# A change to a kernel

A Trainium2 kernel in raw Bass. Each change is traced through the code before it is run; then its result is given, and at the end why.

## The inputs

From the reference program:

~~~python
D_MODEL = 1024
BATCH = 1
SEQ = 256
DEPTH = 2
N_A = DEPTH // 2
PLE_DIM = 256
NORM_EPS = 1e-6
L2_EPS = 1e-6
GDN_QK_HEADS = 8
GDN_V_HEADS = 16
GDN_HEAD_DIM = 128
GDN_CONV = 4
GDN_CHUNK = 64
GDN_QK_W = GDN_QK_HEADS * GDN_HEAD_DIM
GDN_V_W = GDN_V_HEADS * GDN_HEAD_DIM
GDN_CONV_W = 2 * GDN_QK_W + GDN_V_W
GDN_IN_W = GDN_CONV_W + GDN_V_W + 2 * GDN_V_HEADS
NSA_HEADS = 16
NSA_GROUPS = 4
NSA_HEAD_DIM = 64
NSA_REP = NSA_HEADS // NSA_GROUPS
CMP_BLOCK = 32
CMP_STRIDE = 16
CMP_HIDDEN = 256
SEL_BLOCK = 64
SEL_TOPK = 16
WINDOW = 512
Q_BLOCK = 128
FORCED_SCORE = 1e4
NSA_Q_W = NSA_HEADS * NSA_HEAD_DIM
NSA_QG_W = NSA_Q_W + 3 * NSA_HEADS
NSA_KV_W = 6 * NSA_GROUPS * NSA_HEAD_DIM
FFN_HIDDEN = ((8 * D_MODEL + 3 * 256 - 1) // (3 * 256)) * 256
kernel_name = "yoco_gdn_nsa_hybrid"
_drawn_inputs = setup_inputs
def setup_inputs(seed: int = 0) -> dict:
    key = jax.random.key(seed)
    ks = jax.random.split(key, 24)
    f32 = jnp.float32
    n_b = DEPTH - N_A
    def nrm(k, shape, fan_in):
        return jax.random.normal(k, shape, f32) * (fan_in ** -0.5)
    def gain(k, shape):
        return 1.0 + 0.05 * jax.random.normal(k, shape, f32)
    dt = jnp.exp(jax.random.uniform(ks[10], (N_A, GDN_V_HEADS), f32, math.log(1e-3), math.log(1e-1)))
    return {
        "x": jax.random.normal(ks[0], (BATCH, SEQ, D_MODEL), f32),
        "p": jax.random.normal(ks[1], (DEPTH, BATCH, SEQ, PLE_DIM), f32),
        "mix_pre_norm": gain(ks[2], (DEPTH, D_MODEL)),
        "mix_post_norm": gain(ks[3], (DEPTH, D_MODEL)),
        "ffn_pre_norm": gain(ks[4], (DEPTH, D_MODEL)),
        "ffn_post_norm": gain(ks[5], (DEPTH, D_MODEL)),
        "gdn_w_in": nrm(ks[6], (N_A, D_MODEL, GDN_IN_W), D_MODEL),
        "gdn_conv_w": nrm(ks[7], (N_A, GDN_CONV, GDN_CONV_W), GDN_CONV),
        "gdn_a_log": jnp.log(jax.random.uniform(ks[8], (N_A, GDN_V_HEADS), f32, 1.0, 16.0)),
        "gdn_dt_bias": dt + jnp.log(-jnp.expm1(-dt)),
        "gdn_o_norm": gain(ks[9], (N_A, GDN_HEAD_DIM)),
        "gdn_w_out": nrm(ks[11], (N_A, GDN_V_W, D_MODEL), GDN_V_W),
        "kv_norm": gain(ks[12], (D_MODEL,)),
        "kv_w": nrm(ks[13], (D_MODEL, NSA_KV_W), D_MODEL),
        "cmp_pos": 0.1 * jax.random.normal(ks[14], (2, CMP_BLOCK, NSA_HEAD_DIM), f32),
        "cmp_w1": nrm(ks[15], (2, CMP_BLOCK * NSA_HEAD_DIM, CMP_HIDDEN), CMP_BLOCK * NSA_HEAD_DIM),
        "cmp_w2": nrm(ks[16], (2, CMP_HIDDEN, NSA_HEAD_DIM), CMP_HIDDEN),
        "nsa_w_qg": nrm(ks[17], (n_b, D_MODEL, NSA_QG_W), D_MODEL),
        "nsa_w_o": nrm(ks[18], (n_b, NSA_Q_W, D_MODEL), NSA_Q_W),
        "ffn_w_in": nrm(ks[19], (DEPTH, D_MODEL, 2 * FFN_HIDDEN), D_MODEL),
        "ffn_w_out": nrm(ks[20], (DEPTH, FFN_HIDDEN, D_MODEL), FFN_HIDDEN),
        "ple_w_in": nrm(ks[21], (DEPTH, PLE_DIM, D_MODEL), PLE_DIM),
        "ple_w_gate": nrm(ks[22], (DEPTH, D_MODEL, D_MODEL), D_MODEL),
    }
def setup_inputs(seed=0):
    import zlib
    import numpy as np
    out = dict(_drawn_inputs(seed))
    spreads = {}
    factors = {}
    for name, (base, spread) in spreads.items():
        noise = np.random.default_rng([zlib.crc32(name.encode()), seed]).standard_normal(out[name].shape)
        drawn = base * np.exp(spread * noise) if base else spread * noise
        out[name] = __import__('jax').numpy.asarray(drawn.astype(out[name].dtype))
    for name, factor in factors.items():
        out[name] = (out[name] * factor).astype(out[name].dtype)
    return out
~~~

## The kernel

This version passes the check below. Parts that the changes do not touch are left out, as marked.

~~~python
from contextlib import ExitStack
import concourse.bass as bass
from concourse import mybir
P = 128
T = 256
TT = T // P
DM = 1024
KD = DM // P
HK, HV, HD = 8, 16, 128
CONVW = (2 * HK + HV) * HD
FFN = 2816
KF = FFN // P
NH, NG, ND = 16, 4, 64
NR = NH // NG
NC = (T - 32) // 16 + 1
# ... lines 16 to 18 left out
NEG = -1e30
# ... lines 20 to 28 left out
AX = mybir.AxisListType.X
STAGES = [("qkv", 8, 1), ("z", 4, 1), ("gout", 4, 2), ("fin0", 11, 1), ("fout0", 8, 4),
          ("pin0", 1, 0), ("gate0", 2, 1),
          ("kv", 3, 1), ("q", 2, 1), ("wo", 2, 1), ("fin1", 11, 1), ("fout1", 8, 4),
# ... lines 33 to 35 left out
U0, B0 = {}, {}
_u = _b = 0
for _n, _p, _s in STAGES:
    U0[_n], B0[_n] = _u, _b
# ... lines 40 to 48 left out
def build(nc, x, p, mix_pre_norm, mix_post_norm, ffn_pre_norm, ffn_post_norm, gdn_w_in, gdn_conv_w, gdn_a_log,
          gdn_dt_bias, gdn_o_norm, gdn_w_out, kv_norm, kv_w, cmp_pos, cmp_w1, cmp_w2, nsa_w_qg, nsa_w_o,
          ffn_w_in, ffn_w_out, ple_w_in, ple_w_gate, out):
    with ExitStack() as ctx:
        def sb(name, shape, dt=F32):
            return ctx.enter_context(nc.sbuf_tensor(name, shape, dt))
        def sem(name):
            return ctx.enter_context(nc.semaphore(name))
# ... lines 57 to 59 left out
        xhi = sb("x_hi", [P, KD, T], F32R)
        xlo = sb("x_lo", [P, KD, T], F32R)
# ... lines 62 to 83 left out
        wgt = sb("w_gates", [P, KD, 3 * NH])
# ... lines 85 to 88 left out
        w2k = sb("w2k", [P, 2, 2, ND])
        w2v = sb("w2v", [P, 2, ND])
        ptok = sb("p_tok", [P, 2, TT, 256])
        gates = sb("gates", [P, TT, 3 * NH])
# ... lines 93 to 96 left out
        cmask = sb("cmp_mask", [P, TT, NC])
        rmask = sb("row_masks", [P, NR])
        hcol = sb("head_rstd_cols", [P, TT, 16])
        tcol = sb("table_cols", [P, 24])
        cst = sb("cmp_stats", [P, 3, TT * NH])
        hst = sb("head_stats", [P, 2, 3, 4])
# ... lines 103 to 146 left out
        kdup = ar(2, NG, T)
# ... lines 148 to 151 left out
        kcd = ar(60)
        vrep = ar(NG, ND)
        cb = ar(2, 2)
        hrep = ar(NG, 2, 60)
        cs = ar(TT, NH, NC)
        qT = scr[:, 0:8, :]
# ... lines 158 to 160 left out
        qf = ar(2, T)
        ar = views(gdn[:, 4096:12288])
        pct = ar(NG, T)
        kf = ar(2, T)
        vff = ar(2, TT, ND)
        pcf = ar(T)
        vz = ar(NR, ND)
        pts = ar(2, 2, 3, P)
        otok = scr[:, 0:8, :].rearrange("p (a b) t -> p a (b t)", a=TT)
        ps = ctx.enter_context(nc.psum_tensor("ps", [P, 8, 512], F32))
        def bank(b, *shape):
            n = 1
            for v in shape:
                n *= v
            v = ps[:, b, 0:n]
            names = "abcd"[:len(shape)]
            return v.rearrange(f"p ({' '.join(names)}) -> p {' '.join(names)}", **dict(zip(names, shape))) \
                if len(shape) > 1 else v
        def over(ap, axis, n):
            shape = list(ap.shape)
            shape.insert(axis, n)
            return ap.unsqueeze(axis).to_broadcast(shape)
        def gain(col, k):
            return vecs[:, col + k:col + k + 1]
        MIXPRE, MIXPOST, FFNPRE, FFNPOST, KVN, ONORM, POS = (0, 8), (16, 24), (32, 40), (48, 56), 64, 72, 96
        landed = [sem("landed0"), sem("landed1")]
        S = {}
        for name in ("tk_ps tk_sb wt_act wt_dve hi_done lo_done lo_pool unit_done bank_free x_in vec_in small_in cst_pool cst_dve xt_ps h_ready "
# ... lines 189 to 194 left out
                     "ablk_act ablk_dve hrep_sb pts_act pts_dve out_act w1_in hid_ps hb_sb hid_sb kc_ps kc_sb "
                     "gt_ps gt_dve gt_done cs_ps cs_dve cs_act pct_ps pct_sb fx_act fx_dve "
                     "sc_ps mx_dve p_act rl_dve pw_dve ptr_ps pts_sb av_ps ahi alo out_ps out_sb out_st").split():
            S[name] = sem(name)
        def block_copies(copy, v, done):
            for par in range(2):
                for e in range(2):
                    src = ckv[64 * e:64 * e + 64, v].rearrange("p t (n c r) -> p c t n r", c=8, r=2)[:, :, :, :, par]
                    dst = ablk[64 * par:64 * par + 64, v, :, 0:60].rearrange("p c (t e n) -> p c t e n", t=2, e=2)
                    for half in range(2):
                        for t in range(2):
                            last = copy(dst[:, 8 * half:8 * half + 8, t, e, :], src[:, :, t, half:half + NC], *cargs(v))
                        last.then_inc(done, 1)
            copy(ablk[:, v, :, 60], vecs[:, POS + 16 * v:POS + 16 * v + 16], *cargs(v)).then_inc(done, 1)
        def cargs(v):
            return (ACT.Copy,) if v == 0 else ()
# ... lines 211 to 220 left out
        def source(stage, i, q):
            cols = bass.ds(i * (2 * UW) + q * UW, UW)
            one = bass.ds(i * UW, UW)
            if stage == "qkv":
                return win[:, :, cols]
            if stage == "z":
                return win[:, :, bass.ds(i * (2 * UW) + (CONVW + q * UW), UW)]
            if stage == "gout":
                return wout[:, 8 * q:8 * q + 8, one]
            if stage[:3] == "fin":
                w = fin[int(stage[3])]
                return w[:, :, one] if q == 0 else w[:, :, bass.ds(i * UW + FFN, UW)]
# ... lines 233 to 237 left out
            return {"kv": wkv, "q": wqg, "wo": wwo}[stage][:, :, cols]
# ... lines 239 to 275 left out
        def _(pool):
# ... lines 277 to 299 left out
            sel(cmask[:, :, :], cmask[:, :, :], ALU.is_ge, NEG, -31, [[P, TT], [-16, NC]], 1)
# ... lines 301 to 308 left out
            sel(rmask[:, :], rmask[:, :], ALU.is_ge, 0.0, 0, [[-NC, NR]], 1)
            sel(rmask[:, :], rmask[:, :], ALU.is_ge, 0.0, NC - 1, [[NC, NR]], -1)
# ... lines 311 to 318 left out
            with pool.Fori(0, 4) as j:
                pool.wait_ge(S["ktok_ps"], j + 1)
                for c in range(2):
                    g.tensor_tensor(gtri[:, c], over(gdec[:, c, bass.ds(j * 4, 4)], 2, P), over(tri_le[:, :], 1, 4),
# ... lines 323 to 336 left out
        def _(pe):
            mm = nc.tensor.matmul
            def transpose(o, i):
                return nc.tensor.transpose(o, i, ident[:, :])
            def stage_unit(name, q, xh, xl, i, bank_wait=True, operand=None):
                pe.wait_ge(S["lo_done"], i * 2 + (U0[name] + q + 1))
                if name == "qkv" and not (isinstance(i, int) and i == 0):
                    pe.wait_ge(S["lo_pool"], i * 2 + (q - 1))
                if bank_wait:
                    pe.wait_ge(S["bank_free"], i * 2 + (B0[name] + q - 1))
                def products(tile, k, first, end):
                    o, col = bank(q, 2, T)[:, tile, :], k * UW + tile * P
                    mm(o, whi[:, q, col:col + P], xh(k), start=first, stop=False, skip_group_check=True)
                    mm(o, whi[:, q, col:col + P], xl(k), start=False, stop=False, skip_group_check=True)
                    return mm(o, wlo[:, q, col:col + P], xh(k), start=False, stop=end, skip_group_check=True)
                if operand is None:
                    for tile in range(2):
                        for k in range(KD):
                            last = products(tile, k, k == 0, k == KD - 1)
                else:
                    for k in range(KD):
                        operand(k)
                        for tile in range(2):
                            last = products(tile, k, k == 0 and tile == 0, k == KD - 1)
                last.then_inc(S["unit_done"], 1)
            def stage_pair(name, xh, xl, i, bank_wait=True):
                for q in range(2):
                    stage_unit(name, q, xh, xl, i, bank_wait)
            def values_unit(name, i):
                pe.wait_ge(S["lo_done"], i * 2 + (U0[name] + 2))
                pe.wait_ge(S["bank_free"], i * 2 + B0[name])
                for a in range(TT):
                    o = bank(1, TT, T)[:, a, :]
                    tok = slice(a * P, (a + 1) * P)
# ... lines 371 to 376 left out
            def keys_unit(name, i):
                pe.wait_ge(S["lo_done"], i * 2 + (U0[name] + 1))
                pe.wait_ge(S["bank_free"], i * 2 + (B0[name] - 1))
# ... lines 380 to 387 left out
            def x_hi(k):
                return xhi[:, k, :]
            def x_lo(k):
# ... lines 391 to 415 left out
            def accumulating(name, ks, operand, n):
                per = len(ks)
                for grp in range(4):
                    for q in range(per):
                        pe.wait_ge(S["lo_done"], U0[name] + grp * per + q + 1)
                        if q == 0:
                            pe.wait_ge(S["bank_free"], B0[name] + grp - 1)
# ... lines 423 to 438 left out
            def logit_rows(c0, n, b, hi_k, lo_k):
                o, cols = ps[0:n, b, 0:T], slice(c0, c0 + n)
# ... lines 441 to 461 left out
            stage_unit("qkv", 0, x_hi, x_lo, 0, False, operand=lambda k: pe.wait_ge(S["xlo_done"], k + 1))
            stats(0, cols=True)
            stage_unit("qkv", 1, x_hi, x_lo, 0, False)
            pe.wait_ge(S["wt_dve"], 2)
            pe.wait_ge(S["h_ready"], 4)
            logit_rows(0, 2 * HV, 4, x_hi, x_lo)
            stage_pair("qkv", x_hi, x_lo, 1)
            logit_cols(2 * HV, 4, 1, S["ba_ps"])
            def head_sums(src, ready, done):
                for s in range(8):
                    pe.wait_ge(ready, s + 1)
                    for hd in (2 * s, 2 * s + 1):
                        for a in range(TT):
                            last = mm(bank(2, TT, 16)[:, a, hd:hd + 1], src[:, hd, a * P:(a + 1) * P], ones[:, 0:1],
# ... lines 476 to 488 left out
            with pe.Fori(2, 5) as i:
                stage_pair("qkv", x_hi, x_lo, i)
            pe.wait_ge(S["root_done"], 1)
            head_sums(scr, S["l2_sq"], S["l2_ps"])
            with pe.Fori(5, PAIRS["qkv"]) as i:
                stage_pair("qkv", x_hi, x_lo, i)
# ... lines 495 to 502 left out
            with pe.Fori(0, 4) as j:
                pe.wait_ge(S["bank_free"], j * 2 + B0["z"])
                pe.wait_ge(S["oT_sb"], j * 2 + 1)
                pe.wait_ge(S["kqf_sb"], j * 2 + 2)
                for c in range(2):
                    tok = slice(c * P, (c + 1) * P)
# ... lines 509 to 612 left out
            pe.wait_ge(S["bank_free"], B0["gout"])
# ... lines 614 to 617 left out
            def ffn_and_ple(layer):
                n = 2 + 4 * layer
                fin_, fout_, pin_, gate_ = (f"{v}{layer}" for v in ("fin", "fout", "pin", "gate"))
                stage_unit(fin_, 0, x_hi, x_lo, 0, operand=lambda k: pe.wait_ge(S["xlo_done"], 8 * (1 + 4 * layer) + k + 1))
                stats(n)
                stage_unit(fin_, 1, x_hi, x_lo, 0)
                with pe.Fori(1, PAIRS[fin_]) as i:
                    stage_pair(fin_, x_hi, x_lo, i)
# ... lines 626 to 648 left out
                stage_unit(gate_, 0, x_hi, x_lo, 0, operand=lambda k: pe.wait_ge(S["xlo_done"], 8 * (2 + 4 * layer) + k + 1))
                stage_unit(gate_, 1, x_hi, x_lo, 0)
                stage_pair(gate_, x_hi, x_lo, 1)
            ffn_and_ple(0)
            stage_unit("kv", 0, bighi, biglo8, 0, operand=lambda k: pe.wait_ge(S["xlo_done"], 8 * 3 + k + 1))
            stats(4, cols=True)
            stage_unit("kv", 1, bighi, biglo8, 0)
# ... lines 656 to 662 left out
                for e in range(2):
                    for c in range(16):
                        last = mm(bank(4 + v, 2, 61)[:, e, :], pw1[:, v, c, e * P:(e + 1) * P], ablk[:, v, c, :],
                                  start=c == 0, stop=c == 15)
            last.then_inc(S["hid_ps"], 1)
            pe.wait_ge(S["xlo_done"], 8 * 5)
# ... lines 669 to 675 stand in the diff
            last.then_inc(S["kc_ps"], 1)
            pe.wait_ge(S["gt_dve"], 2)
            for gr in range(NG):
                for e in range(2):
# ... lines 680 to 700 stand in the diff
                    pe.wait_ge(S["fx_act"], gi * 2 + 2)
                if not skip:
                    pe.wait_ge(S["p_act"], gi * 8 + (2 * r - 2))
                s1, s0 = bank(2 + 2 * (r % 2), 2, T), bank(3 + 2 * (r % 2), 2, P)
                for b in range(2):
                    mm(s0[:, b, :], qf[half, r // 2, 0:P], kf[half, b, 0:P], start=b == 0, stop=False,
                       skip_group_check=True)
                mm(s0, identb[:, :], over(causb[:, :], 1, 2), start=False, stop=True, skip_group_check=True)
                for b in range(2):
                    mm(s1[:, b, :], qf[half, r // 2, P:T], kf[half, b, :], start=b == 0, stop=False,
# ... lines 711 to 716 stand in the diff
                    if not skip:
                        pe.wait_ge(S["pts_act"], gi * 8 + (2 * r + b - 1))
                    transpose(bank(6 + b, 3, P)[:, 0, :], pr0[:, r % 2, b, :])
                    for s in range(2):
                        last = transpose(bank(6 + b, 3, P)[:, 1 + s, :], pr1[:, r % 2, b, s * P:(s + 1) * P])
                    last.then_inc(S["ptr_ps"], 1)
            def output(gi, r, first):
# ... lines 724 to 728 left out
                o = ps[64 * (r % 2):64 * (r % 2) + 64, r // 2, 0:T]
# ... lines 730 to 736 left out
            def group(gi, first, last):
                scores(gi, 1, first)
                turned(gi, 0, first)
                if not first:
                    output(gi - 1, 3, False)
                for r in (2, 3):
                    scores(gi, r, False)
                    turned(gi, r - 1, False)
                    output(gi, r - 2, first)
                if not last:
# ... lines 747 to 753 stand in the diff
            group(NG - 1, False, True)
            output(NG - 1, 3, False)
            pe.wait_ge(S["alo"], 8)
            for i in range(2):
                for q in range(2):
                    stage_unit("wo", q, bighi, biglo8, i)
# ... lines 760 to 770 left out
        def _(act):
            A = nc.scalar.activation
            n_tbl = [0]
            def table(func):
                A(tcol[:, n_tbl[0]:n_tbl[0] + 1], epsc[:, 0:1], func)
                n_tbl[0] += 1
            def split(stage, q, i=0):
                u = i * 2 + (U0[stage] + q)
                n = unit_k(stage, q) * UW
                act.wait_ge(landed[q % 2], i * 16 + (8 * U0[stage] + 16 * (q // 2 + 1)))
                if not isinstance(u, int) or u >= 2:
                    act.wait_ge(S["unit_done"], u - 1)
                A(whi[:, q % 2, 0:n], raw[:, q % 2, 0:n], ACT.Copy).then_inc(S["hi_done"], 1)
# ... lines 784 to 802 left out
            def xsplit(dst, cols, e):
                for k in (2 * e, 2 * e + 1):
                    A(dst(k), h[:, k, :], ACT.Copy, scale=gain(cols, k)).then_inc(S["xhi_done"], 1)
            def xh(k):
# ... lines 807 to 809 left out
            def squares_of_y(b, e):
                act.wait_ge(S["bank_free"], b + 1)
# ... lines 812 to 817 left out
            for e in range(4):
                xsplit(xh, MIXPRE[0], e)
            split("qkv", 1)
            root(0, cols=True)
            def silu_qkv(i, q, square=False):
                act.wait_ge(S["conv_done"], i * 2 + (q + 1))
                tiles = bass.ds(i * 4 + 2 * q, 2)
# ... lines 825 to 834 left out
            A(wtok[:, 0, :, 0:2 * HV], wba[:, :, :], ACT.Copy).then_inc(S["wt_act"], 1)
            A(wtok[:, 0, :, 2 * HV:], wgt[:, :, :], ACT.Copy).then_inc(S["wt_act"], 1)
# ... lines 837 to 844 left out
            A(sm[2], sm[2], ACT.Exp, scale=-1.0).then_inc(S["ba_act"], 1)
            A(alog[:, :], alog[:, :], ACT.Exp).then_inc(S["ba_act"], 1)
            table(ACT.Silu)
# ... lines 848 to 862 left out
            A(einc, bank(7, 2, TT, HV)[:, 0], ACT.Exp).then_inc(S["cum_act"], 1)
            A(faft, bank(7, 2, TT, HV)[:, 1], ACT.Exp).then_inc(S["cum_act"], 1)
            A(epsc[:, 3:4], epsc[:, 0:1], ACT.Copy).then_inc(S["oT_sb"], 1)
            act.wait_ge(S["cum_act"], 2)
            act.wait_ge(S["silu_done"], 16)
            with act.Fori(0, 4) as j:
                act.wait_ge(S["l2_done"], j * 2 + 2)
                act.wait_ge(S["oT_sb"], j * 2 + 1)
                A(kqf[:, 0:2, :], qkvT[:, bass.ds(j * 2 + HK, 2), :], ACT.Copy).then_inc(S["kqf_sb"], 1)
                A(kqf[:, 2:4, :], qkvT[:, bass.ds(j * 2, 2), :], ACT.Copy).then_inc(S["kqf_sb"], 1)
                for c in range(2):
                    for part, dst in ((0, dQ), (1, dA)):
                        act.wait_ge(S["decay_ps"], j * 5 + (2 * c + part + 1))
                        A(dst[:, c], bank(2 + 2 * c + part, 4, P), ACT.Exp).then_inc(S["decay_sb"], 1)
                act.wait_ge(S["decay_ps"], j * 5 + 5)
                A(eq, bank(6, 4, P), ACT.Exp).then_inc(S["decay_sb"], 1)
                A(vf, qkvT[:, bass.ds(j * 4 + 2 * HK, 4), :], ACT.Copy).then_inc(S["vf_sb"], 1)
                act.wait_ge(S["ktok_ps"], j + 2)
                A(ktok, bank(7, 2, 2, P), ACT.Copy).then_inc(S["ktok_sb"], 1)
                for c in range(2):
                    act.wait_ge(S["vtok_ps"], j * 2 + (c + 1))
                    for e in range(4):
                        last = A(bv[:, c, e, :], bank(2 + 2 * c, 4, P)[:, e, :], ACT.Copy,
                                 scale=beta[:, c, bass.ds(j * 4 + e, 1)])
# ... lines 887 to 890 left out
                for e in range(4):
                    last = A(bv[:, 0, e, :], vn[:, 0, e, :], ACT.Copy, scale=faft[:, 0, bass.ds(j * 4 + e, 1)])
                last.then_inc(S["fv_sb"], 1)
                act.wait_ge(S["s_ps"], j + 1)
                A(Ss, bank(2, 4, P), ACT.Copy).then_inc(S["s_sb"], 1)
                for c in range(2):
                    act.wait_ge(S["o_ps"], j * 2 + (c + 1))
                    A(oT[:, bass.ds(j * 4, 4), c * P:(c + 1) * P], bank(3 + 2 * c, 4, P), ACT.Copy).then_inc(S["oT_sb"], 1)
# ... lines 899 to 903 left out
            act.wait_ge(S["bank_free"], B0["gout"])
# ... lines 905 to 907 left out
            for s in range(8):
# ... lines 909 to 911 left out
                A(big[:, 2 * s:2 * s + 2, :], oT[:, 2 * s:2 * s + 2, :], ACT.Copy).then_inc(S["ohi_done"], 1)
            def post_then_pre(n, m, cols, stage):
                root(n)
                split(stage, 1)
                for e in range(4):
                    act.wait_ge(S["h_ready"], 4 * m + e + 1)
                    xsplit(xh, cols, e)
                    squares_of_h(n + 1, m, e)
                root(n + 1)
            for gr in range(4):
                for q in range(2 if gr < 3 else 1):
                    split(*(("gout", q, gr + 1) if gr < 3 else ("fin0", q)))
                if gr == 3:
                    table(ACT.Sqrt)
                squares_of_y(B0["gout"] + gr, gr)
            post_then_pre(1, 1, FFNPRE[0], "fin0")
            def ffn_and_ple(layer, after):
                fin_, fout_, pin_, gate_ = (f"{v}{layer}" for v in ("fin", "fout", "pin", "gate"))
                def hidden(i):
                    act.wait_ge(S["bank_free"], i * 2 + (B0[fin_] + 1))
                    A(t1[:, 0], t0[:, 0], ACT.Silu).then_inc(S["sg_done"], 1)
                    act.wait_ge(S["hid_done"], i + (11 * layer + 1))
                    A(big[:, bass.ds(i * 2, 2), :], t2[:, 1], ACT.Copy).then_inc(S["fhi_done"], 1)
                table(ACT.Silu)
# ... lines 936 to 943 left out
                A(phl[:, 0:2, :], bank(3, 2, T), ACT.Copy).then_inc(S["phi_done"], 1)
                split(fout_, 2)
                split(fout_, 3)
                for gr in range(4):
                    for q in range(2):
                        if gr < 3:
                            split(fout_, q, 2 * gr + 2)
                        elif q == 0:
                            split(pin_, 0)
                    if gr == 3:
                        table(ACT.Sqrt)
                    squares_of_y(B0[fout_] + gr, gr)
                    if gr == 3:
                        split(pin_, 1)
                    if gr < 3:
                        for q in (2, 3):
                            split(fout_, q, 2 * gr + 2)
                root(3 + 4 * layer)
                split(gate_, 0)
                for e in range(4):
                    act.wait_ge(S["h_ready"], 4 * (2 + 3 * layer) + e + 1)
                    A(xhi[:, 2 * e:2 * e + 2, :], h[:, 2 * e:2 * e + 2, :], ACT.Copy).then_inc(S["xhi_done"], 2)
                table(ACT.Sigmoid)
# ... lines 967 to 971 left out
                for g in range(4):
                    act.wait_ge(S["unit_done"], U0[gate_] + g + 1)
                    if g >= 2:
                        act.wait_ge(S["bank_free"], B0[gate_] + g - 1)
# ... lines 976 to 987 left out
            for e in range(4):
                xsplit(xh, MIXPRE[1], e)
# ... lines 990 to 992 left out
            act.wait_ge(S["bank_free"], B0["kv"] + 1)
# ... lines 994 to 1000 left out
                for e in range(2):
                    A(hid[:, v, e, :], bank(4 + v, 2, 61)[:, e, 0:60], ACT.Silu, bias=cb[:, v, e:e + 1]).then_inc(S["hid_sb"], 1)
            split("q", 0, 1)
            split("q", 1, 1)
            split("wo", 0)
# ... lines 1006 to 1019 stand in the diff
                if not skip:
                    act.wait_ge(S["ptr_ps"], gi * 8 + (2 * r - 2))
                for b in range(2):
                    A(pr0[:, r % 2, b, :], s0[:, b, :], ACT.Exp, scale=ND ** -0.5, bias=hst[:, r % 2, 1, b:b + 1],
                      accum_out=hst[:, r % 2, 2, b:b + 1])
                    A(pr1[:, r % 2, b, :], s1[:, b, :], ACT.Exp, scale=ND ** -0.5, bias=hst[:, r % 2, 1, 2 + b:3 + b],
                      accum_out=hst[:, r % 2, 2, 2 + b:3 + b]).then_inc(S["p_act"], 1)
            def turned(gi, r, skip):
                if not skip:
                    act.wait_ge(S["av_ps"], gi * 4 + (r - 1))
                for b in range(2):
                    act.wait_ge(S["ptr_ps"], gi * 8 + (2 * r + b + 1))
                    A(pts[:, r % 2, b], bank(6 + b, 3, P), ACT.Copy).then_inc(S["pts_act"], 1)
            def out_hi(gi, c):
                act.wait_ge(S["av_ps"], gi * 4 + (2 * c + 2))
                A(big[:, bass.ds(gi * 2 + c, 1), :], bank(c, 1, T), ACT.Copy).then_inc(S["ahi"], 1)
            def group(gi, first, last):
# ... lines 1037 to 1042 left out
                if not last:
                    act.wait_ge(S["sc_ps"], gi * 4 + 4)
                    operands(gi + 1)
                exps(gi, 3, False)
                turned(gi, 2, False)
                out_hi(gi, 0)
# ... lines 1049 to 1055 stand in the diff
                group(gi, False, False)
            group(NG - 1, False, True)
            out_hi(NG - 1, 1)
            for i in range(2):
                for q in range(2):
                    if i == 0:
                        split("wo", q, 1)
                    elif q == 0:
                        split("fin1", q)
                    else:
                        table(ACT.Sqrt)
                    squares_of_y(B0["wo"] + 2 * i + q, 2 * i + q)
            post_then_pre(5, 4, FFNPRE[1], "fin1")
            ffn_and_ple(1, None)
            for a in range(TT):
                act.wait_ge(S["out_ps"], 2 * a + 2)
                A(otok[:, a, 512:DM], bank(3 + 2 * a, 512), ACT.Copy).then_inc(S["out_act"], 1)
        @block.vector
        def _(dve):
            V = nc.vector
            stt = V.scalar_tensor_tensor
            def split(stage, q, i=0):
                u = i * 2 + (U0[stage] + q)
                n = unit_k(stage, q) * UW
                if stage == "qkv" and not (isinstance(i, int) and i == 0):
                    n = n // 2
                dve.wait_ge(S["hi_done"], u + 1)
                V.tensor_tensor(wlo[:, q % 2, 0:n], raw[:, q % 2, 0:n], whi[:, q % 2, 0:n],
                                ALU.subtract).then_inc(S["lo_done"], 1)
            for t, v in ((rows, 0.0), (ident, 0.0), (ones, 1.0), (causb, 0.0), (cmask, 0.0), (m1t, 1.0),
                         (rmask, 1.0)):
                V.memset(t[tuple([slice(None)] * len(t.shape))], v).then_inc(S["cst_dve"], 1)
# ... lines 1088 to 1101 left out
            def xlo_part(hi, lo, cols, e):
                for k in (2 * e, 2 * e + 1):
                    dve.wait_ge(S["xhi_done"], XN[0] + k + 1)
                    if cols is None:
                        V.tensor_tensor(lo(k), h[:, k, :], hi(k), ALU.subtract).then_inc(S["xlo_done"], 1)
                    else:
                        stt(out=lo(k), in0=h[:, k, :], scalar=gain(cols, k), in1=hi(k), op0=ALU.mult,
                            op1=ALU.subtract).then_inc(S["xlo_done"], 1)
                if e == 3:
                    XN[0] += KD
            def xsplit(hi, lo, cols):
                for e in range(4):
                    xlo_part(hi, lo, cols, e)
            def xh(k):
                return xhi[:, k, :]
            def xl(k):
                return xlo[:, k, :]
            def times_rstd(dst, q, done_at):
                dve.wait_ge(S["unit_done"], done_at)
                return V.tensor_tensor(dst, bank(q, 2, T), over(rpre[:, :], 1, 2), ALU.mult).then_inc(S["bank_free"], 1)
# ... lines 1122 to 1130 left out
            xsplit(xh, xl, MIXPRE[0])
# ... lines 1132 to 1135 left out
            def conv_in(i, q):
                dve.wait_ge(S["unit_done"], i * 2 + (q + 1))
                V.tensor_tensor(pre[:, q, :, 3:T + 3], bank(q, 2, T), over(rpre[:, :], 1, 2),
                                ALU.mult).then_inc(S["bank_free"], 1)
            def conv(i, q, n0):
                dve.wait_ge(S["bank_free"], i * 2 + (q + 1))
                if not (isinstance(i, int) and i == 0):
                    dve.wait_ge(S["silu_done"], i * 2 + (q - 1))
                for j in range(4):
                    for e in range(2):
                        if j:
                            dve.wait_ge(S["conv_dve"], n0 + 2 * (j - 1) + e + 1)
                        w = cw[:, j, bass.ds(i * 4 + 2 * q + e, 1)]
# ... lines 1149 to 1151 left out
                        else:
                            ins = stt(out=acc[:, q, e, :], in0=src, scalar=w, in1=acc[:, q, e, :], op0=ALU.mult, op1=ALU.add)
                        ins.then_inc(S["conv_done"] if (j, e) == (3, 1) else S["conv_dve"], 1)
            def logit_copy(n, b, count):
                dve.wait_ge(S["tk_ps"], count)
                V.tensor_copy(tkr[0:n, :], ps[0:n, b, 0:T]).then_inc(S["tk_sb"], 1)
# ... lines 1158 to 1162 left out
            for n, (cols, w) in enumerate(((slice(0, 2 * HV), wba), (slice(2 * HV, 80), wgt))):
# ... lines 1164 to 1179 left out
            ba(stt(out=sm[2], in0=sm[0], scalar=-1.0, in1=sm[0], op0=ALU.mult, op1=ALU.max))
# ... lines 1181 to 1186 left out
            for c in (11, 9, 7, 5, 3):
                ba(stt(out=sm[5], in0=sm[5], scalar=1.0 / c, in1=sm[4], op0=ALU.add, op1=ALU.mult))
            ba(stt(out=sm[5], in0=sm[5], scalar=1.0, in1=sm[3], op0=ALU.add, op1=ALU.mult))
            ba(stt(out=sm[1], in0=sm[5], scalar=2.0, in1=sm[1], op0=ALU.mult, op1=ALU.add))
            ba(stt(out=gdec, in0=sm[1], scalar=-1.0, in1=over(alog[:, :], 1, TT), op0=ALU.mult, op1=ALU.mult))
# ... lines 1192 to 1202 left out
            stt(out=nbe, in0=beta, scalar=-1.0, in1=einc, op0=ALU.mult, op1=ALU.mult).then_inc(S["cum_dve"], 1)
# ... lines 1204 to 1209 left out
            with dve.Fori(0, 4) as j:
                dve.wait_ge(S["oT_sb"], j * 2 + 1)
                for c in range(2):
                    dve.wait_ge(S["kq_ps"], j * 2 + (c + 1))
                    dve.wait_ge(S["decay_sb"], j * 5 + (2 * c + 2))
                    for e in range(4):
                        last = stt(out=dA[:, c, e, :], in0=bank(c, 4, P)[:, e // 2, :],
                                   scalar=beta[:, c, bass.ds(j * 4 + e, 1)], in1=dA[:, c, e, :], op0=ALU.mult, op1=ALU.mult)
# ... lines 1218 to 1227 left out
                def z_split(q, part):
                    if part == 0:
                        dve.wait_ge(S["hi_done"], j * 2 + (U0["z"] + q + 1))
                    c4 = slice(512 * part, 512 * part + 512)
# ... lines 1232 to 1234 left out
                def z_out(q):
                    dve.wait_ge(S["unit_done"], j * 2 + (U0["z"] + q + 1))
                    V.tensor_tensor(zT[:, bass.ds(j * 4 + 2 * q, 2), :], bank(6 + q, 2, T), over(rpre[:, :], 1, 2),
                                    ALU.mult).then_inc(S["bank_free"], 1)
# ... lines 1239 to 1268 left out
                for e in range(4):
                    last = stt(out=bv[:, 1, e, :], in0=bank(4, 4, P)[:, e, :], scalar=nbe[:, 1, bass.ds(j * 4 + e, 1)],
# ... lines 1271 to 1282 left out
            for s in range(8):
                o = oT[:, 2 * s:2 * s + 2, :]
                dve.wait_ge(S["on_rows"], s + 1)
                stt(out=o, in0=o, scalar=vecs[:, ONORM:ONORM + 1], in1=bank((3, 4, 5, 6)[s % 4], 2, T), op0=ALU.mult,
# ... lines 1287 to 1295 left out
            def y_out_group(name, gr, per):
                dve.wait_ge(S["unit_done"], U0[name] + per * (gr + 1))
                V.tensor_copy(y[:, 2 * gr:2 * gr + 2, :], bank(gr % 2, 2, T)).then_inc(S["bank_free"], 1)
            YN = [0]
            def post_norm(n, cols, end, lo_part, between=None):
                rstd(n)
                dve.wait_ge(S["rstd_done"], n + 1)
                dve.wait_ge(S["bank_free"], end)
                y0 = YN[0]
                def scaled(e):
                    V.tensor_tensor(y[:, 2 * e:2 * e + 2, :], y[:, 2 * e:2 * e + 2, :], over(rpost[:, :], 1, 2),
                                    ALU.mult).then_inc(S["yn_done"], 1)
                def added(e):
                    dve.wait_ge(S["yn_done"], y0 + e + 1)
                    for k in (2 * e, 2 * e + 1):
                        last = stt(out=h[:, k, :], in0=y[:, k, :], scalar=gain(cols, k), in1=h[:, k, :], op0=ALU.mult,
                                   op1=ALU.add)
                    last.then_inc(S["h_ready"], 1)
                scaled(0)
                scaled(1)
                added(0)
                scaled(2)
                added(1)
                if between:
                    between()
                lo_part(0)
                scaled(3)
                added(2)
                lo_part(1)
                added(3)
                lo_part(2)
                lo_part(3)
                YN[0] += 4
            for gr in range(4):
# ... lines 1330 to 1336 stand in the diff
                dve.wait_ge(S["rstd_done"], 3 + 4 * layer)
                def hidden(i, splits):
                    splits(0)
                    times_rstd(t0[:, 0], 0, i * 2 + (U0[fin_] + 1))
                    splits(1)
                    times_rstd(t2[:, 0], 1, i * 2 + (U0[fin_] + 2))
                    dve.wait_ge(S["sg_done"], i + (11 * layer + 1))
                    dve.wait_ge(S["bank_free"], i * 2 + (B0[fin_] + 2))
                    V.tensor_tensor(t2[:, 1], t1[:, 0], t2[:, 0], ALU.mult).then_inc(S["hid_done"], 1)
                    dve.wait_ge(S["fhi_done"], i + (11 * layer + 1))
                    V.tensor_tensor(big[:, bass.ds(i * 2 + KF, 2), :], t2[:, 1], big[:, bass.ds(i * 2, 2), :],
# ... lines 1348 to 1355 left out
                for gr in range(4):
                    for q in range(2):
                        if gr < 3:
                            split(fout_, q, 2 * gr + 2)
                        elif q == 0:
                            split(pin_, 0)
                    y_out_group(fout_, gr, 4)
                    if gr == 3:
                        split(pin_, 1)
                    if gr < 3:
                        for q in (2, 3):
                            split(fout_, q, 2 * gr + 2)
                post_norm(3 + 4 * layer, FFNPOST[layer], B0[gate_], lambda e: xlo_part(xh, xl, None, e),
                          lambda: split(gate_, 0))
                split(gate_, 1)
                def next_lo(e):
                    xlo_part(lambda k: big[:, k, :], lambda k: big[:, KD + k, :], KVN, e)
                for g in range(4):
# ... lines 1374 to 1380 left out
                    V.tensor_tensor(t0[:, g % 2], bank(4 + g, 2, T), t1[:, g % 2], ALU.mult).then_inc(S["bank_free"], 1)
                    dve.wait_ge(S["bank_free"], B0[gate_] + g + 1)
# ... lines 1383 to 1390 left out
            xsplit(xh, xl, MIXPRE[1])
# ... lines 1392 to 1396 left out
            dve.wait_ge(S["bank_free"], B0["kv"] + 2)
            block_copies(V.tensor_copy, 1, S["ablk_dve"])
            for b in range(2):
                split(*(("kv", 0, 2) if b == 0 else ("q", 0)))
                dve.wait_ge(S["unit_done"], U0["kv"] + 2 * b + 3)
                for e in range(2):
                    src = slice(64 * e, 64 * e + 64)
                    for d in range(2):
                        dst = kdup[64 * d:64 * d + 64, b].rearrange("p (t h) s -> p t h s", h=2)[:, :, e, :]
                        last = V.tensor_tensor(dst, bank(0, 2, T)[src], over(rpre[src, :], 1, 2), ALU.mult)
                last.then_inc(S["bank_free"], 1)
# ... lines 1408 to 1411 left out
                last.then_inc(S["bank_free"], 1)
            dve.wait_ge(S["hid_ps"], 1)
            for v in range(2):
                V.tensor_copy(cb[:, v], bank(4 + v, 2, 61)[:, :, 60]).then_inc(S["hb_sb"], 1)
            logit_copy(3 * NH, 7, 2)
            dve.wait_ge(S["hid_sb"], 4)
            for e in range(2):
                V.tensor_copy(hrep[:, :, e, :].rearrange("p g (r n) -> p g r n", r=NR),
                              over(hid[:, 1, e, :].rearrange("p (g n) -> p g n", g=NG), 2, NR)).then_inc(S["hrep_sb"], 1)
# ... lines 1421 to 1435 stand in the diff
                n_cs[0] += 1
                dve.wait_ge(S["cs_dve"], n_cs[0])
            dve.wait_ge(S["cs_ps"], 1)
            for e in range(2):
                csw(V.tensor_tensor(cs.rearrange("p a (h e) n -> p a h e n", e=2)[:, :, :, e, :],
                                    bank(3 - e, TT, NH // 2, NC), over(cmask[:, :, :], 2, NH // 2), ALU.add))
            csf = cs.rearrange("p a h n -> p (a h) n")
# ... lines 1443 to 1456 stand in the diff
            def values(gi, first):
                if not first:
                    dve.wait_ge(S["av_ps"], gi * 4)
                V.tensor_copy(vff.rearrange("p b a d -> p (b a) d"),
                              vtk.rearrange("p b a (g d) -> p (b a) g d", g=NG)[:, :, bass.ds(gi, 1), :]
                              .rearrange("p b g d -> p b (g d)")).then_inc(S["fx_dve"], 1)
# ... lines 1463 to 1475 stand in the diff
                    l = hst[:, r % 2, 2, :].rearrange("p (a b) -> p a b", a=TT)[:, :, b:b + 1]
                    V.reciprocal(l, l).then_inc(S["rl_dve"], 1)
                    dve.wait_ge(S["rl_dve"], gi * 16 + (4 * r + 2 * b + 1))
                    stt(out=l, in0=l, scalar=1e30, in1=gates[:, :, bass.ds(gi * 12 + (3 * r + 1 + b), 1)], op0=ALU.min,
                        op1=ALU.mult).then_inc(S["rl_dve"], 1)
                    dve.wait_ge(S["rl_dve"], gi * 16 + (4 * r + 2 * b + 2))
# ... lines 1482 to 1484 left out
            def out_lo(gi, c):
                dve.wait_ge(S["ahi"], gi * 2 + (c + 1))
                V.tensor_tensor(big[:, bass.ds(gi * 2 + (KD + c), 1), :], bank(c, 1, T),
                                big[:, bass.ds(gi * 2 + c, 1), :], ALU.subtract).then_inc(S["alo"], 1)
            def group(gi, first, last):
                weights(gi, 0)
                maxima(gi, 1)
                weights(gi, 1)
                values(gi, first)
                maxima(gi, 2)
                if not first:
                    out_lo(gi - 1, 1)
                weights(gi, 2)
                maxima(gi, 3)
                weights(gi, 3)
# ... lines 1500 to 1506 stand in the diff
            group(NG - 1, False, True)
            out_lo(NG - 1, 1)
            for i in range(2):
                for q in range(2):
                    if i == 0 or q == 0:
                        split(*(("wo", q, 1) if i == 0 else ("fin1", q)))
# ... lines 1513 to 1519 stand in the diff
                dve.wait_ge(S["out_ps"], 2 * a + 1)
                V.tensor_copy(otok[:, a, 0:512], bank(2 + 2 * a, 512)).then_inc(S["out_sb"], 1)
    return nc
_INS = ["x", "p", "mix_pre_norm", "mix_post_norm", "ffn_pre_norm", "ffn_post_norm", "gdn_w_in", "gdn_conv_w",
        "gdn_a_log", "gdn_dt_bias", "gdn_o_norm", "gdn_w_out", "kv_norm", "kv_w", "cmp_pos", "cmp_w1", "cmp_w2",
        "nsa_w_qg", "nsa_w_o", "ffn_w_in", "ffn_w_out", "ple_w_in", "ple_w_gate"]
# ... lines 1526 to 1539 left out
~~~

## The check

Each version is built for the chip and then run in the instruction-level simulator with its race detector on. The run must end, and the outputs must be finite and agree with the reference within bounds. A version can fail by a data race, a semaphore race, a deadlock, NaN or inf, wrong values, a read of memory that it has not written, or a refusal by the build. The simulator fills memory that was never written with NaN and refuses most reads of bytes that still belong to an earlier tile. The race detector takes semaphore waits and drains, with what follows from them, as order. Queue order serves between TensorE's matmuls and transposes, except in the row-tile case below; on another engine it does not order a compute instruction's write after an earlier compute instruction's read, whatever the distance. It also counts as data races, when nothing orders them, two engines on one PSUM bank and 32-partition quadrant, reads included; two matmuls from different row tiles of one tiling mode into one bank and quadrant; and two Pool instructions in which different Q7 cores both read or both write the same 16 partitions, the cores being counted from each operand's start partition. A wait on an engine's compute instruction covers its earlier compute instructions. Most reads of SBUF or PSUM bytes last written under another tensor's name are refused, padding included.

## Change 1, to the kernel above

~~~diff
--- before.py
+++ after.py
@@ -669,7 +669,7 @@
             logit_rows(2 * HV, 3 * NH, 7, x_hi, x_lo)
             stage_pair("q", x_hi, x_lo, 0)
             logit_cols(3 * NH, 7, 2, S["gt_ps"])
-            stage_pair("q", x_hi, x_lo, 1)
+            stage_unit("q", 0, x_hi, x_lo, 1)
             pe.wait_ge(S["hid_sb"], 4)
             for e in range(2):
                 last = mm(bank(6, 60), w2k[:, e].rearrange("p d n -> p (d n)"), hid[:, 0, e, :], start=e == 0, stop=e == 1)
@@ -680,21 +680,9 @@
                     last = mm(ps[0:60, 7, gr * ND:(gr + 1) * ND],
                               hrep[:, gr, e, :], w2v[:, e, :], start=e == 0, stop=e == 1)
             last.then_inc(S["kc_ps"], 1)
+            stage_unit("q", 1, x_hi, x_lo, 1)
             pe.wait_ge(S["kc_sb"], 1)
             pe.wait_ge(S["bank_free"], B0["wo"])
-            for a in range(TT):
-                for hd in range(NH):
-                    half = slice(64 * (hd % 2), 64 * (hd % 2) + 64)
-                    last = mm(bank(3 - hd % 2, TT, NH // 2, NC)[:, a, hd // 2, :], qT[half, hd // 2, a * P:(a + 1) * P],
-                              kcd[half, (hd // NR) * NC:(hd // NR + 1) * NC], start=True, stop=True)
-            last.then_inc(S["cs_ps"], 1)
-            pe.wait_ge(S["cs_dve"], 10)
-            for gr in range(NG):
-                for a in range(TT):
-                    last = transpose(bank(4 + gr // 2, 2, T)[0:60, gr % 2, a * P:(a + 1) * P],
-                                     cs[:, a, NR * gr:NR * gr + NR, :].rearrange("p h n -> p (h n)"))
-            last.then_inc(S["pct_ps"], 1)
-            pe.wait_ge(S["pct_sb"], 2)
             def scores(gi, r, skip):
                 half = slice(64 * (r % 2), 64 * (r % 2) + 64)
                 if r == 0:
@@ -711,6 +699,21 @@
                        skip_group_check=True)
                 mm(s1[:, :, P:T], identb[:, :], over(causb[:, :], 1, 2), start=False, stop=True,
                    skip_group_check=True).then_inc(S["sc_ps"], 1)
+            for a in range(TT):
+                for hd in range(NH):
+                    half = slice(64 * (hd % 2), 64 * (hd % 2) + 64)
+                    last = mm(bank(3 - hd % 2, TT, NH // 2, NC)[:, a, hd // 2, :], qT[half, hd // 2, a * P:(a + 1) * P],
+                              kcd[half, (hd // NR) * NC:(hd // NR + 1) * NC], start=True, stop=True)
+            last.then_inc(S["cs_ps"], 1)
+            pe.wait_ge(S["cs_dve"], 2)
+            scores(0, 0, True)
+            pe.wait_ge(S["cs_dve"], 9)
+            for gr in range(NG):
+                for a in range(TT):
+                    last = transpose(bank(6 + gr // 2, 2, T)[0:60, gr % 2, a * P:(a + 1) * P],
+                                     cs[:, a, NR * gr:NR * gr + NR, :].rearrange("p h n -> p (h n)"))
+            last.then_inc(S["pct_ps"], 1)
+            pe.wait_ge(S["pct_sb"], 2)
             def turned(gi, r, skip):
                 for b in range(2):
                     pe.wait_ge(S["pw_dve"], gi * 8 + (2 * r + b + 1))
@@ -747,7 +750,6 @@
                     scores(gi + 1, 0, False)
                 turned(gi, 3, False)
                 output(gi, 2, first)
-            scores(0, 0, True)
             group(0, True, False)
             with pe.Fori(1, NG - 1) as gi:
                 group(gi, False, False)
@@ -1006,14 +1008,17 @@
             split("wo", 1)
             act.wait_ge(S["gt_dve"], 2)
             A(gates[:, :, :], gates[:, :, :], ACT.Sigmoid).then_inc(S["gt_done"], 1)
+            table(ACT.Exp)
+            def operands(gi):
+                A(qf, qT[:, bass.ds(gi * 2, 2), :], ACT.Copy).then_inc(S["fx_act"], 1)
+                A(kf, kdup[:, :, bass.ds(gi, 1), :].rearrange("p b g s -> p (b g) s"), ACT.Copy).then_inc(S["fx_act"], 1)
+            act.wait_ge(S["bank_free"], B0["wo"])
+            operands(0)
             act.wait_ge(S["cs_dve"], 5)
             A(cs, cs, ACT.Exp, scale=ND ** -0.5).then_inc(S["cs_act"], 1)
             act.wait_ge(S["pct_ps"], 1)
             for e in range(2):
-                A(pct[0:60, 2 * e:2 * e + 2, :], ps[0:60, 4 + e, 0:512].rearrange("p (a b) -> p a b", a=2), ACT.Copy).then_inc(S["pct_sb"], 1)
-            def operands(gi):
-                A(qf, qT[:, bass.ds(gi * 2, 2), :], ACT.Copy).then_inc(S["fx_act"], 1)
-                A(kf, kdup[:, :, bass.ds(gi, 1), :].rearrange("p b g s -> p (b g) s"), ACT.Copy).then_inc(S["fx_act"], 1)
+                A(pct[0:60, 2 * e:2 * e + 2, :], ps[0:60, 6 + e, 0:512].rearrange("p (a b) -> p a b", a=2), ACT.Copy).then_inc(S["pct_sb"], 1)
             def exps(gi, r, skip):
                 act.wait_ge(S["mx_dve"], gi * 12 + (3 * r + 3))
                 s1, s0 = bank(2 + 2 * (r % 2), 2, T), bank(3 + 2 * (r % 2), 2, P)
@@ -1049,7 +1054,6 @@
                 if not last:
                     exps(gi + 1, 0, False)
                 turned(gi, 3, False)
-            operands(0)
             exps(0, 0, True)
             group(0, True, False)
             with act.Fori(1, NG - 1) as gi:
@@ -1330,7 +1334,8 @@
                 for q in range(2 if gr < 3 else 1):
                     split(*(("gout", q, gr + 1) if gr < 3 else ("fin0", q)))
                 y_out_group("gout", gr, 2)
-            post_norm(1, MIXPOST[0], B0["fin0"], lambda e: xlo_part(xh, xl, FFNPRE[0], e), lambda: split("fin0", 1))
+            post_norm(1, MIXPOST[0], B0["fin0"], lambda e: xlo_part(xh, xl, FFNPRE[0], e))
+            split("fin0", 1)
             rstd(2)
             def ffn_and_ple(layer, after):
                 fin_, fout_, pin_, gate_ = (f"{v}{layer}" for v in ("fin", "fout", "pin", "gate"))
@@ -1421,15 +1426,23 @@
             for i in range(2):
                 for q in range(2):
                     split(*(("q", q, 1) if i == 0 else ("wo", q)))
+                    if i and q:
+                        dve.wait_ge(S["kc_ps"], 2)
+                        V.tensor_copy(kcd, bank(6, 60)).then_inc(S["kc_sb"], 1)
+                        V.tensor_copy(vrep[0:60], ps[0:60, 7, 0:256].rearrange("p (g d) -> p g d", g=NG)).then_inc(S["kc_sb"], 1)
                     times_rstd(qT[:, 4 * i + 2 * q:4 * i + 2 * q + 2, :], q, U0["q"] + 2 * i + q + 1)
                 if i == 0:
                     dve.wait_ge(S["gt_ps"], 1)
                     for a in range(TT):
                         V.tensor_scalar(gates[:, a, :], bank(7, TT, 3 * NH)[:, a, :], rcol[:, a:a + 1], None,
                                         ALU.mult).then_inc(S["gt_dve"], 1)
-            dve.wait_ge(S["kc_ps"], 2)
-            V.tensor_copy(kcd, bank(6, 60)).then_inc(S["kc_sb"], 1)
-            V.tensor_copy(vrep[0:60], ps[0:60, 7, 0:256].rearrange("p (g d) -> p g d", g=NG)).then_inc(S["kc_sb"], 1)
+            def maxima(gi, r):
+                dve.wait_ge(S["sc_ps"], gi * 4 + (r + 1))
+                s1, s0 = bank(2 + 2 * (r % 2), 2, T), bank(3 + 2 * (r % 2), 2, P)
+                V.tensor_reduce(out=hst[:, r % 2, 0, 0:2], in_=s0, axis=AX, op=ALU.max).then_inc(S["mx_dve"], 1)
+                V.tensor_reduce(out=hst[:, r % 2, 0, 2:4], in_=s1, axis=AX, op=ALU.max).then_inc(S["mx_dve"], 1)
+                dve.wait_ge(S["mx_dve"], gi * 12 + (3 * r + 2))
+                V.tensor_scalar(hst[:, r % 2, 1, :], hst[:, r % 2, 0, :], -(ND ** -0.5), None, ALU.mult).then_inc(S["mx_dve"], 1)
             n_cs = [0]
             def csw(ins):
                 ins.then_inc(S["cs_dve"], 1)
@@ -1443,14 +1456,14 @@
             csw(V.tensor_reduce(out=cst[:, 0, :], in_=csf, axis=AX, op=ALU.max))
             csw(V.tensor_scalar(cst[:, 0, :], cst[:, 0, :], -1e25, None, ALU.max))
             csw(V.tensor_tensor(csf, csf, over(cst[:, 0, :], 2, NC), ALU.subtract))
+            maxima(0, 0)
             dve.wait_ge(S["cs_act"], 1)
             csw(V.tensor_reduce(out=cst[:, 1, :], in_=csf, axis=AX, op=ALU.add))
-            csw(V.tensor_scalar(cst[:, 1, :], cst[:, 1, :], 1e-30, None, ALU.max))
             csw(V.reciprocal(cst[:, 1, :], cst[:, 1, :]))
             dve.wait_ge(S["gt_done"], 1)
             g4 = gates[:, :, :].rearrange("p a (h b) -> p a h b", b=3)
-            csw(V.tensor_tensor(cst[:, 2, :].rearrange("p (a h) -> p a h", a=TT),
-                                cst[:, 1, :].rearrange("p (a h) -> p a h", a=TT), g4[:, :, :, 0], ALU.mult))
+            csw(stt(out=cst[:, 2, :].rearrange("p (a h) -> p a h", a=TT), in0=cst[:, 1, :].rearrange("p (a h) -> p a h", a=TT),
+                    scalar=1e30, in1=g4[:, :, :, 0], op0=ALU.min, op1=ALU.mult))
             csw(V.tensor_tensor(csf, csf, over(cst[:, 2, :], 2, NC), ALU.mult))
             dve.wait_ge(S["pct_sb"], 2)
             dve.wait_ge(S["kc_sb"], 2)
@@ -1463,13 +1476,6 @@
                 V.tensor_copy(pcf[0:60, :], pct[0:60, bass.ds(gi, 1), :].rearrange("p g q -> p (g q)")).then_inc(S["fx_dve"], 1)
                 V.tensor_tensor(vz[0:60], over(vrep[0:60, bass.ds(gi, 1), :].rearrange("p g d -> p (g d)"), 1, NR),
                                 over(rmask[0:60, :], 2, ND), ALU.mult).then_inc(S["fx_dve"], 1)
-            def maxima(gi, r):
-                dve.wait_ge(S["sc_ps"], gi * 4 + (r + 1))
-                s1, s0 = bank(2 + 2 * (r % 2), 2, T), bank(3 + 2 * (r % 2), 2, P)
-                V.tensor_reduce(out=hst[:, r % 2, 0, 0:2], in_=s0, axis=AX, op=ALU.max).then_inc(S["mx_dve"], 1)
-                V.tensor_reduce(out=hst[:, r % 2, 0, 2:4], in_=s1, axis=AX, op=ALU.max).then_inc(S["mx_dve"], 1)
-                dve.wait_ge(S["mx_dve"], gi * 12 + (3 * r + 2))
-                V.tensor_scalar(hst[:, r % 2, 1, :], hst[:, r % 2, 0, :], -(ND ** -0.5), None, ALU.mult).then_inc(S["mx_dve"], 1)
             def weights(gi, r):
                 for b in range(2):
                     dve.wait_ge(S["p_act"], gi * 8 + (2 * r + b + 1))
@@ -1500,7 +1506,6 @@
                 out_lo(gi, 0)
                 if not last:
                     maxima(gi + 1, 0)
-            maxima(0, 0)
             group(0, True, False)
             with dve.Fori(1, NG - 1) as gi:
                 group(gi, False, False)
@@ -1513,7 +1518,8 @@
                     gr = 2 * i + q
                     dve.wait_ge(S["unit_done"], U0["wo"] + gr + 1)
                     V.tensor_copy(y[:, 2 * gr:2 * gr + 2, :], bank(q, 2, T)).then_inc(S["bank_free"], 1)
-            post_norm(5, MIXPOST[1], B0["fin1"], lambda e: xlo_part(xh, xl, FFNPRE[1], e), lambda: split("fin1", 1))
+            post_norm(5, MIXPOST[1], B0["fin1"], lambda e: xlo_part(xh, xl, FFNPRE[1], e))
+            split("fin1", 1)
             rstd(6)
             ffn_and_ple(1, None)
             for a in range(TT):
~~~

### Trace

1. Hunks in order.
   - PE: q pair 1 is split into two units. Unit (1,1) moves after the `kc_ps` increments. The compressed-score block moves below `def scores`.
   - PE: `scores(0, 0, True)` (banks 2, 3) goes after `cs_dve` 2. The transposes wait for 9 instead of 10 and use banks 6, 7 instead of 4, 5. The old `scores(0, 0, True)` is removed.
   - ACT: `table(ACT.Exp)` is added, `operands(0)` (qf, kf, `fx_act`) moves earlier behind `bank_free`, and pct is read from banks 6, 7.
   - DVE: the fin0 split moves after `post_norm`.
   - DVE: the kcd and vrep copies move before the last q `times_rstd`, and `maxima` is defined earlier.
   - DVE: `maxima(0, 0)` moves before the `cs_act` wait. The 1e-30 clamp goes, and a `min 1e30` is fused into the gate product.
   - DVE: the old `maxima` and its call go, and the fin1 split moves likewise.

2. Can the q reorder deadlock?
   - PE unit (1,0) finishes. PE then waits `hid_sb` 4 and `gt_dve` 2. DVE makes `gt_dve` after the i=0 trips, before any wait on later work.
   - `kc_ps` reaches 2, then unit (1,1) runs. Its `bank_free` wait is 2+B0+0, given by the i=0 trips. Its weights were split at i=0, q=1.
   - DVE `split("wo", 1)` needs ACT's split, which waits `unit_done >= U0["wo"]`, meaning unit (1,1) is done. PE needs nothing later than `gt_dve` for that.
   - DVE then takes `kc_ps` 2, copies, and frees the bank. PE's `kc_sb` and `bank_free` waits follow. There is no cycle.

3. Are banks 6 and 7 safe?
   - Bank 7 holds the gate logits until `gt_dve` 2, which PE awaits before the v products.
   - The kc and vrep reads on DVE precede the last q `bank_free`, and PE awaits `B0["wo"]`. The new transposes into 6 and 7 are therefore ordered after both copies.
   - ACT reads them after `pct_ps`. PE awaits `pct_sb` 2 before `turned` writes the same banks.

4. Count of `cs_dve`: two adds (1, 2), reduce max 3, clamp 4, subtract 5, reduce add 6, reciprocal 7, stt 8, product 9. ACT's wait for 5 still sits on the subtract, and PE's wait for 9 on the last product. Each `csw` waits on its own count, so DVE read-after-write is covered.

5. Banks 2 and 3 under `scores(0, 0, True)`.
   - Even heads (rows 0-63) write bank 3 and odd heads (rows 64-127) bank 2. Head 0 of the scores then writes both from rows 0-63.
   - PE's queue alone would not order different row tiles. The chain `cs_ps` 1, DVE reads, `cs_dve` 2 does, and it covers DVE's PSUM reads as well.
   - The next write of these banks is `scores(0, 2)`, which waits `p_act` 2. The ACT exps behind that wait `mx_dve` 3, after both maxima reads.

6. Does `scores(0, 0)` have its operands, and can it block?
   - It waits `fx_act` 2. ACT gives it after `act.wait_ge(S["bank_free"], B0["wo"])`, before the `cs_dve` 5 wait. DVE reaches that `bank_free` before the cs chain.
   - `maxima(0, 0)` needs `sc_ps` 1, which needs only `cs_dve` 2 and `fx_act` 2. DVE has already given 5. This closes without a cycle.
   - The hst bytes are separate from cst, and `mx_dve` keeps its order 1, 2, 3.

7. Do the earlier qf and kf writes hit live bytes?
   - kf lies in `views(gdn[:, 4096:12288])`, after pct's 1024 elements. The view of qf depends on lines 158 to 160, left out; the base of the `ar` that gave kcd and cs is left out too.
   - The `bank_free` wait follows DVE's waits on `hid_ps`, `gt_ps`, `hid_sb` and `kc_ps` 2, so hidden weights, hid and hrep have been read. Only kcd and cs are newly alive beside qf. qf and the `ar` that gave kcd and cs cannot be placed from the printed lines, and no overlap is shown.

8. `table(ACT.Exp)` writes one more column of `tcol`, 24 wide. Ten calls can be counted in the printed lines, the new one included. Nothing printed reaches 24.

9. The fin0 and fin1 splits.
   - PE needs `lo_done` for unit 1 only after unit 0, whose `xlo_done` comes from `post_norm`. ACT has already made `hi_done` in `post_then_pre`, before its `h_ready` waits.
   - The split therefore finds its input. `rstd` comes after it as before, and the order of `lo_done` stays q 0, q 1. It closes.

10. What does the reciprocal receive now that the clamp is gone?
   - The mask keeps block n for token t where t - 16n - 31 >= 0. Tokens 0 to 30 keep none, so all fifteen entries are filled with NEG = -1e30.
   - The row maximum is -1e30, raised by `ALU.max` with -1e25 to -1e25. The subtract leaves about -1e30.
   - `A(cs, cs, ACT.Exp, scale=ND ** -0.5)` gives exp(-1.25e29) = 0, so the reduce add gives exactly 0.
   - Before, 0 was raised to 1e-30 and the reciprocal was 1e30. Now `V.reciprocal(cst[:, 1, :], cst[:, 1, :])` takes 0 and produces inf in all 16 head columns of those tokens, on every run.

11. Does the inf reach an output?
   - The stt computes min(inf, 1e30) = 1e30, times the sigmoid gate, which is finite. That multiplies csf, which is 0 for those rows, so the product is 0, as before.
   - The values are unchanged, but an infinite value is written to `cst[:, 1, :]` and read back.
   - The attention sums in `weights` use the same min after a reciprocal. There the diagonal key keeps each sum at about 1 or more, so that code never makes an inf. The Trainium skill does not say what a reciprocal of 0 returns.

12. Weighing. Reordering, banks, counts and waits close. The riskiest new access, `scores(0, 0, True)` into banks 2 and 3, is closed by `pe.wait_ge(S["cs_dve"], 2)`. The one deliberate hazard is 1/0 for tokens 0 to 30. It is certain on every schedule and masked before any output. The check lists NaN or inf among its failures, so the forecast is that the inf at this reciprocal is met first. If only outputs are tested for finiteness, the version should pass.

Verdict before the run: it produces NaN or inf (chance of passing: 46 in 100).

### Result

The version produced NaN or inf.

~~~text
NonfiniteError: cmp_stats has 496 nonfinite elements, 12.109375%
~~~

## Trying a fix

Step 10 found this fault: the 496 nonfinite elements of `cmp_stats` are its 31 tokens times 16 head columns. The repair must keep zero from `V.reciprocal`, so the 1e-30 clamp returns; the product becomes `cs_dve` 10, which PE must await.

~~~diff
--- before.py
+++ after.py
@@ -708,5 +708,5 @@
             pe.wait_ge(S["cs_dve"], 2)
             scores(0, 0, True)
-            pe.wait_ge(S["cs_dve"], 9)
+            pe.wait_ge(S["cs_dve"], 10)
             for gr in range(NG):
                 for a in range(TT):
@@ -1460,4 +1460,5 @@
             dve.wait_ge(S["cs_act"], 1)
             csw(V.tensor_reduce(out=cst[:, 1, :], in_=csf, axis=AX, op=ALU.add))
+            csw(V.tensor_scalar(cst[:, 1, :], cst[:, 1, :], 1e-30, None, ALU.max))
             csw(V.reciprocal(cst[:, 1, :], cst[:, 1, :]))
             dve.wait_ge(S["gt_done"], 1)
~~~

The clamp gives the reciprocal at least 1e-30, so its result stays near 1e30 and finite; the fused minimum is then harmless. The final product is the tenth `cs_dve` increment, matching the PE wait, while ACT's count of 5 is unaffected. The remaining risk is a fault hidden by the early stop, such as an overlap of the earlier `qf` or `kf` writes with live bytes in unprinted arenas. The closed waits make that unlikely. Chance of passing: 88 in 100.

The patched version passed the check.

The run confirms the restored clamp and the PE wait for `cs_dve` 10 together; the patched version was not run on a chip. The patch cures the fault, since the reciprocal no longer receives 0. It gives up one part of the change, the removal of the clamp instruction. The fused `scalar=1e30` minimum stays but has nothing left to mask, so a plain product would serve. No other printed reciprocal shows the same slip.

## Why change 1 failed

The rule comes from the check's text and the message: a nonfinite value in an intermediate tensor that a VectorE instruction reads back as float32 fails, even if no output holds it. Before the change, `V.tensor_scalar(cst[:, 1, :], cst[:, 1, :], 1e-30, None, ALU.max)` protected these lines. By the code's arithmetic an ordinary infinity harms no output; what the chip's reciprocal returns for 0 was not run.

The trace in hindsight. Step 10 decided it, and its arithmetic holds. Step 11 was right that the `stt` minimum hides the infinity downstream, but gives a wrong reason for the attention sums: in `exps` the row's largest score, subtracted through `bias`, gives exp(0) = 1 and keeps each sum at about 1 or more, whichever key holds it, not the diagonal key as such. Step 12 left open whether only outputs are tested; the message settles that an intermediate is tested too. Step 7 rested on left-out arena lines; the patched version keeps that code and passes the simulator check. No second fault showed.

To carry over. When a clamp before a reciprocal is replaced by a minimum after it, check whether any row's sum can be exactly zero, such as a fully masked one; the intermediate infinity already fails this check, even where the later minimum hides it.
